# A change to a kernel

A Trainium2 kernel in raw Bass. Each change is traced through the code before it is run; then its result is given, and at the end why.

## The inputs

From the reference program:

~~~python
D_MODEL = 1024
BATCH = 1
SEQ = 256
DEPTH = 2
GRID_W = 64
CTX_LEN = 256
N_MIXERS = 4
MIX_RET, MIX_NAT, MIX_POOL, MIX_SWA = 0, 1, 2, 3
N_RET = len(range(MIX_RET, DEPTH, N_MIXERS))
N_NAT = len(range(MIX_NAT, DEPTH, N_MIXERS))
N_POOL = len(range(MIX_POOL, DEPTH, N_MIXERS))
N_SWA = len(range(MIX_SWA, DEPTH, N_MIXERS))
EPS = 1e-6
NEG_INF = -1e30
ROPE_BASE = 10000.0
FFN_HIDDEN = 2816
RET_HEADS = 4
RET_QK_DIM = D_MODEL // RET_HEADS
RET_V_DIM = 2 * RET_QK_DIM
RET_CHUNK = 128
NAT_HEADS = 16
NAT_HEAD_DIM = D_MODEL // NAT_HEADS
NAT_KH = 8
NAT_KW = 16
POOL_WINDOWS = (2, 4, 8, 16)
POOL_GROUPS = len(POOL_WINDOWS)
POOL_GROUP_DIM = D_MODEL // POOL_GROUPS
SWA_Q_HEADS = 16
SWA_KV_HEADS = 4
SWA_HEAD_DIM = D_MODEL // SWA_Q_HEADS
SWA_WINDOW = 128
SWA_BLOCK = 128
RMS_EPS = 1e-6
Q_BLOCK = 128
NEG_INF_2 = -1e30
T5_BUCKETS = 32
T5_MAX_EXACT = T5_BUCKETS // 2
T5_MAX_DISTANCE = 1024
DIFF_HEADS = 4
DIFF_HEAD_DIM = 64
MOBA_HEADS = 4
MOBA_HEAD_DIM = 128
def setup_inputs(seed=0):
    out = dict(first_inputs(seed))
    for name, value in second_inputs(seed + 1).items():
        if name != "x":
            out[name + "_2"] = value
    return out
def setup_inputs(seed=0):
    import zlib
    import numpy as np
    out = dict(_drawn_inputs(seed))
    spreads = {}
    factors = {'norm_g': 3.723,
     'ret_gn_g': 8.0,
     'nat_rpb': 8.0,
     'mla_q_norm_2': 5.756,
     'mla_kv_norm_2': 2.858}
    for name, (base, spread) in spreads.items():
        noise = np.random.default_rng([zlib.crc32(name.encode()), seed]).standard_normal(out[name].shape)
        drawn = base * np.exp(spread * noise) if base else spread * noise
        out[name] = jnp.asarray(drawn.astype(out[name].dtype))
    for name, factor in factors.items():
        out[name] = (out[name] * factor).astype(out[name].dtype)
    return out
~~~

## The kernel

This version passes the check below. Parts that the changes do not touch are left out, as marked.

~~~python
from contextlib import ExitStack
import numpy as np
import concourse.bass as bass
from concourse import mybir
F32 = mybir.dt.float32
F32R = mybir.dt.float32r
I32 = mybir.dt.int32
ALU = mybir.AluOpType
ACT = mybir.ActivationFunctionType
AX = mybir.AxisListType
P = 128
D = 1024
DC = D // P
T = 256
T2 = 2 * T
# ... lines 16 to 18 left out
FC = FFN // P
FH = FC // 2
WB = 256
BLK = DC * WB
RAW = 4
SPL = 2
RH, NH, DH, MH = 4, 16, 4, 8
NMOD = 72
MOD0 = 12
# ... lines 28 to 72 left out
NVB, NVC = 104, 72
class Gemm:
    def __init__(self, name, kind, groups, x, tok, dst=None, arg=None):
        self.name, self.kind, self.groups, self.x, self.tok = name, kind, groups, x, tok
        self.dst, self.arg = dst, arg
        self.per_group = len(groups[0][1])
def program(nc, A):
    ctx = ExitStack()
    with ctx:
        def sem(name):
            return ctx.enter_context(nc.semaphore(name))
        def keep(name, shape, dt=F32):
            return ctx.enter_context(nc.sbuf_tensor(name, shape, dt))
        raw = [keep(f"raw{i}", [P, BLK]) for i in range(RAW)]
        wh = [keep(f"w_high{i}", [P, BLK], F32R) for i in range(SPL)]
        wl = [keep(f"w_low{i}", [P, BLK], F32R) for i in range(SPL)]
        h = keep("h", [P, DC, T2])
        cst = keep("cst", [P, C_HOT])
        ones = keep("ones", [P, P])
        vecA = keep("vecA", [P, P])
        vecB = keep("vecB", [P, NVB])
        vecC = keep("vecC", [P, NVC])
        mod = keep("mod", [P, 2 * NMOD, 2])
        nsc = keep("nsc", [P, 6, DC, 2])
        half = keep("half", [P, 6, DC, 2])
        zero = keep("zero", [P, 1])
        eps = keep("eps", [P, 1])
        sc = keep("sc", [P, DC, 2])
# ... lines 101 to 105 left out
        std = keep("std", [P, T2])
        rstd = keep("rstd", [P, T2])
        ident = cst[:, C_ID:C_ID + P]
        def first_named(tensors, prefix):
            return [(prefix + n, sh, dt) for n, sh, dt in tensors]
        def scope(tensors):
# ... lines 112 to 135 stand in the diff
             ("hf2", [P, 2, T], F32), ("act_high", [P, 12, T], F32R), ("act_low", [P, 12, T], F32R),
             ("diff_qk_gate", [P, DC, T], F32), ("v2", [P, 2, 512], F32), ("v3", [P, 2, 512], F32),
             ("cq_high", [P, 2, T], F32R), ("cq_low", [P, 2, T], F32R), ("ckv_high", [P, 1, T], F32R),
# ... lines 139 to 141 left out
             + [(n + "2", [s[0], s[1], min(s[2], T)], d) for n, s, d in att_bufs])
        q2, k2 = sig[:, 0:4, :], sig[:, 4:8, :]
        mixed = h[:, :, T:T2]
# ... lines 145 to 147 left out
        out_buf = [rows_of[:, D * t:D * t + D] for t in range(2)]
        yb = mixed
        bank = [ctx.enter_context(nc.psum_tensor(f"gemm{i}", [P, 512], F32)) for i in range(4)]
        aux = [ctx.enter_context(nc.psum_tensor(f"aux{i}", [P, 512], F32)) for i in range(4)]
        rpb_dram = nc.dram_tensor("rpb_padded", [112, 127], F32)
        t5_dram = nc.dram_tensor("t5_by_distance", [8, 512], F32)
        def kview(w, k0, nk, c0, n):
            return w[k0 * P:(k0 + nk) * P, c0:c0 + n].rearrange("(k p) n -> p k n", p=P)
        def A_groups(w, cols, kbs=((0, DC),), c00=0):
            return [([(kview(w, k0, nk, c00 + c, WB), k0, nk, WB) for k0, nk in kbs],
                     [("A", 0, P), ("A", P, P)]) for c in range(0, cols, WB)]
        def B_groups(w, cols, tiles, c00=0):
            return [([(kview(w, 0, DC, c00 + c, WB), 0, DC, WB)],
                     [("B", t, lambda ap: ap) for t in range(tiles)]) for c in range(0, cols, WB)]
        gemms = []
        def add(*a, **k):
            gemms.append(Gemm(*a, **k))
        X = (lambda c: xh[:, c, :], lambda c: xl[:, c, :])
        Hd = (lambda c: hidh[:, c, :], lambda c: hidl[:, c, :])
        def ffn(l, f, tok, j):
            w_in, w_out = A["ffn_w_in"][l, f], A["ffn_w_out"][l, f]
            for s in range(2):
                groups = []
                for g in range(FH):
                    c0 = (s * FH + g) * P
# ... lines 173 to 180 left out
        def ret_out(hh):
            add(f"ret_out{hh}", "resid", A_groups(A["ret_w_out"][0], D, ((4 * hh, 4),)), Rt, (0, T2), arg=1)
        for hh in range(RH):
            add(f"ret_q{hh}", "scaled", A_groups(wr, 256, c00=256 * hh), X, (0, T2),
                dst=lambda i: qk[:, i, :], arg=1.0)
            add(f"ret_k{hh}", "scaled", A_groups(wr, 256, c00=1024 + 256 * hh), X, (0, T2),
                dst=lambda i: qk[:, 2 + i, :], arg=1.0 / 16)
            add(f"ret_v{hh}", "scaled", B_groups(wr, 512, 4, c00=2048 + 512 * hh), X, (0, T2),
                dst=lambda i: vr[:, i % 4, (i // 4) * WB:(i // 4 + 1) * WB], arg=1.0)
            if hh:
                ret_out(hh - 1)
            add(f"ret_g{hh}", "silu", A_groups(wr, 512, c00=4096 + 512 * hh), X, (0, T2),
                dst=lambda i: gr[:, i, :])
# ... lines 194 to 197 left out
        for g in range(4):
            add(f"nat_q{g}", "scaled", A_groups(wn, WB, c00=WB * g), X, (0, T),
                dst=lambda i, g=g: nq[:, 2 * g + i, :], arg=0.125)
            add(f"nat_k{g}", "scaled", A_groups(wn, WB, c00=D + WB * g), X, (0, T2),
                dst=lambda i, g=g: nk[:, 2 * g + i, :], arg=1.0)
            add(f"nat_v{g}", "scaled", B_groups(wn, WB, 4, c00=2 * D + WB * g), X, (0, T2),
                dst=lambda i, g=g: nv[:, i, WB * g:WB * g + WB], arg=1.0)
# ... lines 205 to 209 left out
        for l in range(2):
            w = A["w_in_2"][l]
            for a, (name, s, qb, kb_, vb) in enumerate((("diff", 0.125, q2, k2, v2),
# ... lines 213 to 216 left out
                add(f"{name}_v{l}", "scaled", B_groups(w, 512, 2, c00=o + 1024), Y, L,
                    dst=lambda i, b=vb: b[:, i % 2, (i // 2) * WB:(i // 2 + 1) * WB], arg=1.0)
            add(f"mla_cq{l}", "scaled", A_groups(w, 256, c00=3072), Y, L, dst=lambda i: cq[:, i, :], arg=1.0)
            add(f"mla_ckv{l}", "scaled", [([(kview(w, 0, DC, 3328, 160), 0, DC, 160)],
                                          [("A", 0, P), ("A", 64, 96)])], Y, L,
                dst=lambda i: (ckv[:, :], kpe[64:96, :])[i], arg=1.0)
# ... lines 223 to 227 left out
            add(f"mla_ukv{l}", "scaled", [([(kview(A["mla_w_ukv_2"][l], 0, 1, 0, 1024), 0, 1, 1024)],
                                          [("A", P * i, P) for i in range(MH)] + [("B", t, vcols) for t in range(2)])],
                (lambda c: ckh[:, c, :], lambda c: ckl[:, c, :]), L,
                dst=lambda i: mk[0:64, i, :] if i < MH else mv[:, i - MH, :], arg=1.0)
# ... lines 232 to 236 left out
            for s in range(4):
                add(f"up{l}{s}", "relu2", A_groups(A["w_up_2"][l], D, c00=s * D), Y, L)
                add(f"down{l}{s}", "copy_y", A_groups(A["w_down_2"][l], D, ((s * DC, DC),)),
                    (lambda c, s=s: ah[:, c - s * DC, :], lambda c, s=s: al[:, c - s * DC, :]), L, arg=s)
# ... lines 241 to 243 left out
        for g in gemms:
            G[g.name] = g
            g.n0, g.s0, g.hid0, g.mix0, g.rl0 = chunks, blocks, hids, mixes, relus
            for bl, ch in g.groups:
                chunks += len(ch)
                for i, b in enumerate(bl):
                    block_list.append(b)
                    blocks += 1
                    if i == len(bl) - 1:
# ... lines 253 to 260 left out
            mixes += g.nch if g.kind == "mix" and g.arg else 0
        NB = blocks
        seq = [("m", b) for b in range(MOD0)]
        mod_after = {}
# ... lines 265 to 271 stand in the diff
                seq.append(("m", mod_after[i]))
        slot_of, value_of, counts = {}, {}, [0] * RAW
        for pos, (kind, i) in enumerate(seq):
            two = kind == "w" and len(block_list[i][0].shape) == 4
            counts[pos % RAW] += 32 if two else 16
            slot_of[kind, i], value_of[kind, i] = pos % RAW, counts[pos % RAW]
# ... lines 278 to 283 left out
        def nmod(l, j):
            return dict(scale=lambda c, ts: nsc[:, 3 * l + j, c, ts:ts + 1],
                        bias=lambda c, ts: mod[:, l * NMOD + 24 * j + c, ts:ts + 1])
        def gcol(v, o):
            return dict(scale=lambda c, ts: v[:, o + c:o + c + 1], bias=lambda c, ts: zero[:, 0:1])
        N1 = dict(buf=(xh, xl, xt, sq), nc=DC, dim=D, src=lambda c: h[:, c, :])
        N2 = dict(buf=(yh, yl, yt, sq2), nc=DC, dim=D, src=lambda c: h[:, c, :])
        for l in range(2):
            for j in range(3):
                add_norm(f"n{l}{j}", **N1, tok=T if (l, j) == (1, 2) else T2, how="split", **nmod(l, j),
                         after={(0, 0): "init", (0, 1): "out001", (0, 2): "ret_out3", (1, 0): "out011",
                                (1, 1): "out101", (1, 2): "nat_o"}[l, j])
        add_norm("final", **N1, tok=T, how="assign", **gcol(vecA, VA["final"]), after="out111")
# ... lines 297 to 383 left out
        ret_consts_in = sem("ret_consts_in")
        raw_in = [sem(f"raw_in{i}") for i in range(RAW)]
        chunk_mod = sem("mod_row_in_psum")
# ... lines 387 to 392 stand in the diff
        w_low = sem("w_low_ready")
        block_used = sem("partial_block_used")
        chunk_ready = sem("chunk_ready")
# ... lines 396 to 398 left out
        hid_high = sem("hidden_high_ready")
        hid_low = sem("hidden_low_ready")
# ... lines 401 to 475 left out
        def wait_gemm_out(eng, name):
            wait_chunk_out(eng, G[name].n1 - 2)
            wait_chunk_out(eng, G[name].n1 - 1)
# ... lines 479 to 514 left out
        class Chain:
            def __init__(self, eng, s):
                self.eng, self.s, self.n = eng, s, 0
            def __call__(self, ins):
                self.n += 1
                ins.then_inc(self.s, 1)
# ... lines 521 to 523 left out
        def _(sp):
            sp.dma_start(cst[:, :], A["consts"][:, 0:C_HOT]).then_inc(consts_in, 16)
            for r0, n, i, src in (
# ... lines 527 to 540 left out
                sp.dma_start(vrows[r0:r0 + n, i, :], flat).then_inc(rows_in, 16)
            def load_block(pos):
                slot = pos % RAW
                if pos >= RAW:
                    kind, i = seq[pos - RAW]
                    if kind == "w":
                        sp.wait_ge(w_low, 2 * i + 2)
# ... lines 548 to 554 stand in the diff
                    dst = raw[slot][:, :].rearrange("p (k n) -> p k n", k=DC)
                    sp.dma_start(dst, kview(A["w_mod"][l], 0, DC, c0, WB)).then_inc(raw_in[slot], 16)
                    return
                ap, k0, nk, w = block_list[i]
                if len(ap.shape) == 4:
                    for s in range(2):
                        dst = raw[slot][:, 0:nk * w].rearrange("p (k s n) -> p k s n", k=nk, s=2)[:, :, s, :]
                        sp.dma_start(dst, ap[:, :, s, :]).then_inc(raw_in[slot], 16)
                    return
                dst = raw[slot][:, 0:nk * w].rearrange("p (k n) -> p k n", k=nk)
                sp.dma_start(dst, ap).then_inc(raw_in[slot], 16)
            for b in range(4):
                load_block(b)
            for t in range(4):
                src = A["x"] if t < 2 else A["ctx"]
                sp.dma_start(xrows[:, t, :], src[0, P * (t % 2):P * (t % 2) + P, :]).then_inc(x_in, 16)
            for b in range(4, len(seq)):
                load_block(b)
            for t in range(2):
                sp.wait_ge(out_rows, 4 * (t + 1))
                sp.dma_start(A["out"][0, P * t:P * t + P, :],
                             out_buf[t]).then_inc(out_stored, 16)
# ... lines 577 to 582 stand in the diff
            pool.memset(rpbp[:, :], 0.0).then_inc(pool_ready, 1)
            pool.memset(tab[:, :], 1.0).then_inc(pool_ready, 1)
            pool.wait_ge(pool_ready, 5)
            dsrc = lambda a: bass.AP(a.tensor, a.offset, [[0, P], [1, 4]])
# ... lines 587 to 590 left out
            pool.dma_start(hot[:, :], A["consts"][0:33, C_HOT:C_HOT + 512]).then_inc(small_in, 16)
# ... lines 592 to 595 left out
            pool.wait_ge(t5_row, 1)
            pool.dma_start(t5_dram.ap(), gt5[:, :]).then_inc(t5_out, 16)
            pool.wait_ge(x_turned, 8)
            pool.wait_ge(h_init, 8)
# ... lines 600 to 607 stand in the diff
                    pool.wait_ge(s_ready, atts["nat0"].u0 + 2 * (hd - 2) + 2)
                for r2 in range(2):
                    src = bass.AP(rpb_dram, (7 * hd + 1 - r2) * 127, [[1, 64], [127, 6], [1, 64]])
                    pool.dma_start(tt[64 * r2:64 * r2 + 64, hd % 2, :, :], src).then_inc(tt_in[hd % 2], 16)
# ... lines 612 to 618 left out
        def _(act):
            chain = Chain(act, act_chain)
            split = [0]
            def splits_upto(s):
                while split[0] <= min(s, NB - 1):
                    i = split[0]
                    _, _, nk, w = block_list[i]
                    act.wait_ge(raw_in[slot_of["w", i]], value_of["w", i])
                    if i >= SPL:
                        wait_block_used(act, i - SPL)
                    for a, b in halves(nk, w):
                        act.activation(wh[i % SPL][:, a:b], raw[slot_of["w", i]][:, a:b], ACT.Copy).then_inc(w_high, 1)
# ... lines 631 to 653 left out
            def gemm(name):
# ... lines 655 to 661 left out
                for bl, ch in g.groups:
                    s += len(bl)
                    splits_upto(s)
                    for ci, (o, a0, M) in enumerate(ch):
# ... lines 666 to 669 left out
                        if g.kind == "scaled":
                            if n % 2 == 0:
                                act.wait_ge(chunk_ready, n + 1)
                                dst = g.dst(i)
                                act.activation(dst, scaled_src(g, i, ps, dst), ACT.Copy, scale=g.arg).then_inc(free(n), 1)
                        elif g.kind == "silu":
                            act.wait_ge(chunk_ready, n + 1)
                            act.activation(g.dst(i), ps[:, 0:tok], ACT.Silu).then_inc(free(n), 1)
                        elif g.kind == "sigmoid":
                            act.wait_ge(chunk_ready, n + 1)
                            act.activation(g.dst(i), ps[:, 0:tok], ACT.Sigmoid).then_inc(free(n), 1)
# ... lines 681 to 700 left out
            def attention(name):
# ... lines 702 to 711 left out
                def out_high(t):
# ... lines 713 to 716 left out
                    dst = tile["out"][0] if isinstance(tile["out"], tuple) else tile["out"]
# ... lines 718 to 786 left out
            for hh in range(RH):
# ... lines 788 to 794 left out
                act.activation(dx[:, 1, :], cret[:, C_DIFF:C_DIFF + 384], ACT.Exp, bias=f2, scale=f).then_inc(rd_exp, 1)
# ... lines 796 to 799 left out
                act.activation(dx[:, 0, :], dx[:, 0, :], ACT.Exp).then_inc(rd_exp, 1)
                if hh:
                    for v in range(4):
# ... lines 803 to 805 left out
                        act.activation(oc[:, v, :], aux[(v + 3) % 4][:, :], ACT.Copy).then_inc(r_of, 1)
# ... lines 807 to 817 left out
            for v in range(4):
# ... lines 819 to 821 left out
                act.activation(oc[:, v, :], aux[(v + 3) % 4][:, :], ACT.Copy).then_inc(r_of, 1)
# ... lines 823 to 840 left out
            for l in range(2):
# ... lines 842 to 846 left out
                for hd in range(DH):
# ... lines 848 to 855 left out
                    act.activation(std[:, 0:T], aux[3][:, 0:T], ACT.Sqrt, bias=eps[:, 0:1],
# ... lines 857 to 870 left out
                    run(gemm(f"up{l}{s}"))
                    run(gemm(f"down{l}{s}"))
                norm(f"mlp_post{l}")
        @block.vector
        def _(dve):
            chain = Chain(dve, dve_chain)
            split = [0]
            def splits_upto(s):
                while split[0] <= min(s, NB - 1):
                    i = split[0]
                    _, _, nk, w = block_list[i]
                    for j, (a, b) in enumerate(halves(nk, w)):
                        dve.wait_ge(w_high, 2 * i + j + 1)
                        dve.tensor_tensor(wl[i % SPL][:, a:b], raw[slot_of["w", i]][:, a:b],
                                          wh[i % SPL][:, a:b].bitcast(F32), ALU.subtract).then_inc(w_low, 1)
                    split[0] += 1
            def norm(name):
                N = norms[name]
# ... lines 889 to 895 left out
                if N["how"] != "split":
                    for c in range(N["nc"]):
                        if N["how"] == "assign":
                            dve.scalar_tensor_tensor(out=h[:, c, 0:T], in0=h[:, c, 0:T], scalar=N["scale"](c, 0),
                                                     in1=rstd[:, 0:T], op0=ALU.mult, op1=ALU.mult).then_inc(h_update, 1)
                        else:
                            chain(dve.scalar_tensor_tensor(out=yb[:, c, :], in0=yb[:, c, :], scalar=N["scale"](c, 0),
                                                           in1=rstd[:, 0:T], op0=ALU.mult, op1=ALU.mult))
# ... lines 904 to 913 left out
                for k in range(n):
# ... lines 915 to 918 left out
                    dve.scalar_tensor_tensor(out=x_t[:, p % 4, :], in0=N["src"](c)[:, ts * T:ts * T + T],
                                             scalar=N["scale"](c, ts), in1=rstd[:, ts * T:ts * T + T],
                                             op0=ALU.mult, op1=ALU.mult).then_inc(xt_ready, 1)
# ... lines 922 to 925 left out
            def gemm(name):
                g = G[name]
                n, s = g.n0, g.s0
                t0, t1 = g.tok
                tok = t1 - t0
                if n:
# ... lines 932 to 945 stand in the diff
                            if n % 2:
                                dve.wait_ge(chunk_ready, n + 1)
                                dst = g.dst(i)
                                dve.tensor_scalar(dst, scaled_src(g, i, ps, dst), g.arg, None,
                                                  ALU.mult).then_inc(free(n), 1)
                        elif g.kind == "resid":
                            dve.wait_ge(chunk_ready, n + 1)
                            for ts in range(tok // T):
                                ins = dve.scalar_tensor_tensor(
                                    out=h[:, i, ts * T:ts * T + T], in0=ps[:, ts * T:ts * T + T],
                                    scalar=half[:, g.arg, i, ts:ts + 1], in1=h[:, i, ts * T:ts * T + T],
                                    op0=ALU.mult, op1=ALU.add)
                            ins.then_inc(free(n), 1)
                        elif g.kind == "swiglu":
                            pr = g.hid0 + i // 2
                            if n % 2:
                                dve.wait_ge(chunk_ready, n + 1)
                                dve.wait_ge(even_free, n // 2 + 1)
                                if pr >= 2:
                                    dve.wait_ge(hid_low, pr - 1)
                                dve.tensor_tensor(hf[:, pr % 2, 0:tok], sa[:, pr % 2, 0:tok], ps[:, 0:tok],
                                                  ALU.mult).then_inc(odd_free, 1)
                                dve.wait_ge(hid_high, pr + 1)
                                dve.tensor_tensor(hidl[:, i // 2, 0:tok], hf[:, pr % 2, 0:tok],
                                                  hidh[:, i // 2, 0:tok].bitcast(F32), ALU.subtract).then_inc(hid_low, 1)
                        elif g.kind == "relu2":
                            pr = g.hid0 + i
                            dve.wait_ge(chunk_ready, n + 1)
                            if pr >= 2:
                                dve.wait_ge(hid_low, pr - 1)
                            dve.tensor_scalar(yt[:, pr % 4, :], ps[:, 0:T], 0.0, None, ALU.max).then_inc(free(n), 1)
                            dve.wait_ge(free(n), n // 2 + 1)
                            dve.tensor_tensor(hf2[:, pr % 2, :], yt[:, pr % 4, :], yt[:, pr % 4, :],
                                              ALU.mult).then_inc(hid_f, 1)
                            dve.wait_ge(hid_high, pr + 1)
                            dve.tensor_tensor(al[:, i, :], hf2[:, pr % 2, :], ah[:, i, :].bitcast(F32),
                                              ALU.subtract).then_inc(hid_low, 1)
                        elif g.kind == "mix":
                            m = g.mix0 + i
                            dve.wait_ge(chunk_ready, n + 1)
                            if g.arg == 0:
                                dve.tensor_tensor(mixed[:, i, :], ps[:, 0:T], sig[:, i, :], ALU.mult).then_inc(free(n), 1)
                            else:
                                dve.tensor_tensor(yt[:, m % 4, :], ps[:, 0:T], sig[:, i, :], ALU.mult).then_inc(free(n), 1)
# ... lines 990 to 1007 left out
            def attention(name):
                a = atts[name]
                pe_, pt_, dg_, st_ = a.bufs
                def row_max(j):
# ... lines 1012 to 1019 left out
                    dve.tensor_scalar(st_[:, 0, s8:s8 + 1], st_[:, 2, s8:s8 + 1], -1.0, None, ALU.mult).then_inc(s_max, 1)
                def diagonal(j):
# ... lines 1022 to 1029 left out
                    if co is None:
                        dve.tensor_scalar(dg_[:, u % 2, :], ident, st_[:, 3, s8:s8 + 1], None,
                                          ALU.mult).then_inc(dg_ready, 1)
                    else:
                        dve.tensor_scalar(dg_[:, u % 2, :], ident, st_[:, 3, s8:s8 + 1], lamn[:, co:co + 1],
                                          ALU.mult, ALU.mult).then_inc(dg_ready, 1)
# ... lines 1036 to 1045 left out
                def mask_bias(hd):
                    dve.wait_ge(tt_in[hd % 2], 32 * (hd // 2 + 1))
                    b = tt[:, hd % 2, :, :]
                    m = cst[:, C_MASK:C_MASK + 64]
                    for e in range(6):
                        ins = dve.tensor_tensor(tt[:, hd % 2, e, :], tt[:, hd % 2, e, :], m, ALU.add)
                    ins.then_inc(tt_masked, 1)
# ... lines 1053 to 1067 left out
                    yield 1
                out_low(len(a.tiles) - 2)
                out_low(len(a.tiles) - 1)
            def take_rows(q):
                dve.wait_ge(mod_cols, 4 * q + 4)
# ... lines 1073 to 1078 stand in the diff
                v = vecA if b < 36 else vecB
                c = 2 * (b % 36)
                dve.wait_ge(mod_made, i + 1)
                dve.tensor_tensor(mod[:, 2 * b:2 * b + 2, :], aux[i % 2][:, 0:4].rearrange("p (c v) -> p c v", v=2),
                                  v[:, c:c + 2].unsqueeze(2).to_broadcast([P, 2, 2]), ALU.add).then_inc(mod_taken, 1)
            def coefficients(i):
                m0 = NMOD * (i // 3) + 24 * (i % 3)
                for v in range(2):
                    chain(dve.scalar_tensor_tensor(out=nsc[:, i, :, v], in0=mod[:, m0 + 8:m0 + 16, v], scalar=1.0,
                                                   in1=vecA[:, VA["norm_g"] + 8 * i:VA["norm_g"] + 8 * i + 8],
                                                   op0=ALU.add, op1=ALU.mult))
                dve.tensor_scalar(half[:, i, :, :], mod[:, m0 + 16:m0 + 24, :], 1.0 if i % 3 == 1 else 0.5, None,
                                  ALU.mult).then_inc(coef_ready, 1)
            dve.wait_ge(vec_turned, 3)
            for i, (v, w) in enumerate(((vecA, P), (vecB, NVB), (vecC, NVC))):
                dve.tensor_copy(v[:, :], aux[i][:, 0:w]).then_inc(vec_ready, 1)
# ... lines 1095 to 1097 left out
            dve.tensor_copy(gt5[:, :], aux[3][0:8, :]).then_inc(t5_row, 1)
# ... lines 1099 to 1101 left out
            chain(dve.tensor_scalar(lg[:, 2, :], lg[:, 2, :], -1.0, 1e-30, ALU.add, ALU.max))
            chain(dve.reciprocal(lg[:, 2, :], lg[:, 2, :]))
            chain(dve.tensor_tensor(lg[:, 2, :], lg[:, 2, :], lg[:, 1, :], ALU.mult))
            chain(dve.tensor_tensor(lg[:, 2, :], lg[:, 2, :], lg[:, 3, :], ALU.mult))
            chain(dve.tensor_scalar(lg[:, 0, :], dec[:, :], 0.0, None, ALU.min))
            chain(dve.tensor_tensor(lg[:, 4, :], lg[:, 0, :], lg[:, 2, :], ALU.subtract))
            dve.tensor_scalar(lg[:, 5, :], lg[:, 4, :], float(T), None, ALU.mult).then_inc(lg_ready, 3)
            for l in range(2):
                for k in range(2):
                    chain(dve.tensor_tensor(lamp[:, l, k, :], lamv[:, l, 2 * k, :], lamv[:, l, 2 * k + 1, :], ALU.mult))
            for l in range(2):
                for k in range(2):
                    ins = dve.tensor_reduce(lam[:, 2 * l + k:2 * l + k + 1], lamp[:, l, k, :], AX.X, ALU.add)
                    if l + k < 2:
                        chain(ins)
            ins.then_inc(lam_dots, 1)
# ... lines 1118 to 1124 left out
            dve.wait_ge(mod_out, MOD0 // 4)
# ... lines 1126 to 1139 left out
            dve.wait_ge(mod_taken, 36 - MOD0)
# ... lines 1141 to 1143 left out
            def centre(hh):
                dve.wait_ge(r_mu, hh + 1)
                dve.wait_ge(r_of, 4 * hh + 4)
                for v in range(4):
                    dve.scalar_tensor_tensor(out=oc[:, v, :], in0=aux[0][:, :], scalar=-1.0 / 512, in1=oc[:, v, :],
                                             op0=ALU.mult, op1=ALU.add).then_inc(r_cen, 1)
            def gated(hh):
                dve.wait_ge(r_std, hh + 1)
                chain(dve.reciprocal(rstd[:, :], std[:, :]))
                for v in range(4):
# ... lines 1154 to 1156 left out
                    dve.tensor_tensor(oc[:, v, :], oc[:, v, :], gr[:, v, :], ALU.mult).then_inc(r_gat, 1)
                for v in range(4):
                    dve.wait_ge(r_high, 4 * hh + v + 1)
                    dve.tensor_tensor(ol[:, v, :], oc[:, v, :], oh[:, v, :].bitcast(F32), ALU.subtract).then_inc(r_low, 1)
            norm("n01")
            for hh in range(RH):
                if hh == 0:
                    dve.wait_ge(ret_consts_in, 16)
                dve.tensor_scalar(dxb[:, 0:1], lg[:, 4, 4 + hh:5 + hh], -1.0, None, ALU.mult).then_inc(rd_x, 1)
                dve.wait_ge(rd_x, 4 * hh + 1)
                dve.tensor_scalar(dx[:, 0, :], cret[:, C_DB:C_DB + 384], lg[:, 4, 4 + hh:5 + hh], None,
                                  ALU.mult).then_inc(rd_x, 1)
# ... lines 1169 to 1194 left out
                for k, dd in ((0, 0), (1, 1), (2, 0)):
                    dve.wait_ge(r_score, 3 * hh + k + 1)
                    for jt in range(2):
                        ins = dve.tensor_tensor(att[:, 2 * k + jt, :], aux[k][:, T * jt:T * jt + T],
# ... lines 1199 to 1237 left out
            for l in range(2):
# ... lines 1239 to 1243 left out
                for hd in range(DH):
# ... lines 1245 to 1247 left out
                    dve.scalar_tensor_tensor(out=oraw[:, hd, :], in0=oraw[:, hd, :],
                                             scalar=vecC[:, VC["subln"] + l:VC["subln"] + l + 1],
                                             in1=rstd[:, 0:T], op0=ALU.mult, op1=ALU.mult).then_inc(sub_t, 1)
# ... lines 1251 to 1283 left out
            for t in range(2):
                for k in range(4):
                    dve.wait_ge(out_turned, 4 * t + k + 1)
                    dve.tensor_copy(out_buf[t][:, T * k:T * k + T], aux[k][:, 0:T]).then_inc(out_rows, 1)
        @block.tensor
        def _(pe):
            def norm(name):
# ... lines 1291 to 1293 left out
                for c in range(N["nc"]):
                    i = N["sq0"] + c
                    pe.wait_ge(sq_ready, i + 1)
                    if c == 0 and N["u"]:
                        pe.wait_ge(std_ready, N["u"])
# ... lines 1299 to 1315 stand in the diff
                n, s = g.n0, g.s0
                t0, t1 = g.tok
                seen = set()
                for bl, ch in g.groups:
                    for bi, (_, k0, nk, w) in enumerate(bl):
                        pe.wait_ge(w_low, 2 * s + 2)
                        H, L_ = wh[s % SPL], wl[s % SPL]
                        for ci, (o, a0, a1) in enumerate(ch):
# ... lines 1324 to 1327 left out
                            for k in range(nk):
# ... lines 1329 to 1332 left out
                                first, last = bi == 0 and k == 0, bi == len(bl) - 1 and k == nk - 1
                                xhi, xlo = g.x[0](kc), g.x[1](kc)
                                if o == "A":
                                    c0 = k * w + a0
                                    hi, lo = H[:, c0:c0 + a1], L_[:, c0:c0 + a1]
                                    out = ps[0:a1, 0:t1 - t0]
                                    trio = ((hi, xhi[:, t0:t1]), (hi, xlo[:, t0:t1]), (lo, xhi[:, t0:t1]))
                                else:
                                    hi, lo = a1(H[:, k * w:k * w + w]), a1(L_[:, k * w:k * w + w])
                                    nn = w if w == WB else 512
                                    out = ps[:, 0:nn]
                                    q0 = P * a0
                                    trio = ((xhi[:, q0:q0 + P], hi), (xhi[:, q0:q0 + P], lo), (xlo[:, q0:q0 + P], hi))
                                for j, (l_, r_) in enumerate(trio):
                                    ins = pe.matmul(out, l_, r_, start=first and j == 0, stop=last and j == 2)
                            if bi == len(bl) - 1:
# ... lines 1349 to 1356 stand in the diff
            def normed(name):
                N = norms[name]
                per = N["tok"] // T
                return lambda kc: pe.wait_ge(x_low, N["p0"] + per * (kc + 1))
            def attention(name, after):
# ... lines 1362 to 1366 left out
                def scores(j):
# ... lines 1368 to 1376 left out
                    b0, b1, bias = un["bias"]
                    pe.matmul(aux[u % 2][:, 0:k], un["qk"][0], un["qk"][1], start=True, stop=True,
                              skip_group_check=True)
                    pe.matmul(aux[u % 2][:, b0:b1], order_of[name[:3]], bias, start=False, stop=True,
                              skip_group_check=True).then_inc(s_ready, 1)
                def turn(j):
# ... lines 1383 to 1387 left out
                    if i == nu - 1:
                        if a.t0 + t >= 1:
                            pe.wait_ge(pt_out, a.t0 + t)
                        for kt in range(tile["keys"] // P):
                            for q in range(nu):
                                uq = u - nu + 1 + q
                                ins = pe.matmul(aux[2][:, P * kt:P * kt + P], pe_[:, uq % 2, P * kt:P * kt + P],
                                                dg_[:, uq % 2, :], start=q == 0, stop=q == nu - 1)
                        ins.then_inc(p_used, nu)
                def values(t):
# ... lines 1398 to 1405 left out
                    for kt in range(nkt):
                        ins = pe.matmul(aux[3][r0:r1, 0:P], tile["v"](kt), pt_[:, tg % 2, P * kt:P * kt + P],
                                        start=kt == 0, stop=kt == nkt - 1)
                    ins.then_inc(o_ready, 1)
# ... lines 1410 to 1422 left out
            for i, w in enumerate((P, NVB, NVC)):
                pe.transpose(aux[i][:, 0:w], vrows[0:w, i, :], ident[0:w, 0:w]).then_inc(vec_turned, 1)
            pe.wait_ge(c_silu, 2)
            def mod_turn(b):
# ... lines 1427 to 1430 left out
                for j in range(2):
                    o = 4 * (b % 4) + 2 * j
                    ins = pe.matmul(aux[q % 2][:, o:o + 2], mrow[:, b % 4, P * j:P * j + P], ident[0:2, 0:2],
                                    start=True, stop=True)
                ins.then_inc(mod_cols, 1)
            def mod_rows(b):
                pe.wait_ge(raw_in[b % RAW], value_of["m", b])
                if b >= 4:
                    pe.wait_ge(mod_row, b - 3)
                for k in range(DC):
                    ins = pe.matmul(bank[b % 4][0:2, 0:WB], sc[:, k, :], raw[b % RAW][:, WB * k:WB * k + WB],
# ... lines 1442 to 1454 left out
            for c in range(DC):
# ... lines 1456 to 1459 left out
                for t in range(4):
                    ins = pe.transpose(aux[c % 4][:, P * t:P * t + P], xrows[:, t, P * c:P * c + P], ident)
# ... lines 1462 to 1479 left out
            def mean(hh):
                for v in range(4):
                    pe.wait_ge(r_of, 4 * hh + (v + 1 if v else 2))
                    ins = pe.matmul(aux[0][:, :], ones[:, :], oc[:, v, :], start=v == 0, stop=v == 3)
# ... lines 1484 to 1488 left out
            def ret_out(hh):
                run(gemm(f"ret_out{hh}", lambda kc: pe.wait_ge(r_low, kc + 1)))
            for hh in range(RH):
# ... lines 1492 to 1502 left out
                for k in range(3):
# ... lines 1504 to 1507 left out
                    for jt in range(2):
                        for d in range(2):
                            kk = qr[:, 2 + d, P * jt:P * jt + P] if k == 0 else qk[:, 2 + d, T + P * jt:T + P * jt + P]
                            qq = qk[:, d, T:T2] if k == 2 else qr[:, d, :]
                            ins = pe.matmul(aux[k][:, T * jt:T * jt + T], kk, qq, start=d == 0, stop=d == 1)
# ... lines 1513 to 1516 left out
                for v in range(4):
                    ps = aux[(v + 3) % 4]
                    for q in range(2):
                        js = ((0, 0), (1, 1), (2, 2), (3, 3)) if q == 0 else ((2, 4), (3, 5))
                        for x, (vt, at) in enumerate(js):
                            ins = pe.matmul(ps[:, T * q:T * q + T], vr[:, vt, P * v:P * v + P], att[:, at, :],
# ... lines 1523 to 1587 left out
            for t in range(2):
                for k in range(4):
                    if t:
                        pe.wait_ge(out_rows, k + 1)
                    for c in range(2):
                        ins = pe.transpose(aux[k][:, P * c:P * c + P], h[:, 2 * k + c, P * t:P * t + P], ident)
# ... lines 1594 to 1612 left out
~~~

## The check

Each version is built for the chip and then run in the instruction-level simulator with its race detector on. The run must end, and the outputs must be finite and agree with the reference within bounds. A version can fail by a data race, a semaphore race, a deadlock, NaN or inf, wrong values, a read of memory that it has not written, or a refusal by the build. The simulator fills memory that was never written with NaN and refuses most reads of bytes that still belong to an earlier tile.

## Change 1, to the kernel above

~~~diff
--- before.py
+++ after.py
@@ -112,24 +112,25 @@
             with ExitStack() as s:
                 return [s.enter_context(nc.sbuf_tensor(n, sh, dt)) for n, sh, dt in tensors]
         first = [("xh", [P, DC, T2], F32R), ("xl", [P, DC, T2], F32R), ("xt", [P, 4, T], F32),
-                 ("sq", [P, 2, T2], F32), ("hf", [P, 2, T2], F32)]
-        xh, xl, xt, sq, hf, hidh, hidl = scope(
-            first + [("hid_high", [P, FH, T2], F32R), ("hid_low", [P, FH, T2], F32R)])
+                 ("sq", [P, 2, T2], F32), ("hf", [P, 2, T2], F32),
+                 ("macc", [P, 2, 2, WB], F32)]
+        xh, xl, xt, sq, hf, macc, hidh, hidl, mprod = scope(
+            first + [("hid_high", [P, FH, T2], F32R), ("hid_low", [P, FH, T2], F32R), ("mprod", [P, 2, WB], F32)])
         sa = sq
         xrows = scope(first_named(first, "i_") + [("pad0", [P, 11 * T2], F32), ("xrows", [P, 4, D], F32), ("vrows", [P, 3, P], F32),
                                ("lamv", [P, 2, 4, 64], F32), ("lamp", [P, 2, 2, 64], F32), ("rpbp", [112, 127], F32),
                                ("gt5", [8, 512], F32), ("tab", [33, 8], F32),
-                               ("hot", [33, 512], F32), ("mrow", [2, 4, WB], F32)])[6:]
+                               ("hot", [33, 512], F32), ("mrow", [2, 4, WB], F32)])[7:]
         xrows, vrows, lamv, lamp, rpbp, gt5, tab, hot, mrow = xrows
         oh, ol, cret, qk, qr, vr, gr, att, oc, dx = scope(first_named(first, "r_") + [
             ("ret_high", [P, 4, T2], F32R), ("ret_low", [P, 4, T2], F32R), ("cret", [P, C_RET], F32),
             ("qk", [P, 4, T2], F32), ("qr", [P, 4, T], F32), ("vr", [P, 4, T2], F32), ("gr", [P, 4, T2], F32),
-            ("att", [P, 6, T], F32), ("oc", [P, 4, T2], F32), ("dx", [P, 3, 384], F32)])[5:]
+            ("att", [P, 6, T], F32), ("oc", [P, 4, T2], F32), ("dx", [P, 3, 384], F32)])[6:]
         att_bufs = [("pexp", [P, 2, 512], F32), ("ptr", [P, 2, 512], F32), ("dg", [P, 2, P], F32),
                     ("stat", [P, 4, 8], F32)]
         nah, nal, nq, nk, nv, tt, pexp, ptr, dg, stat = scope(first_named(first, "n_") + [
             ("nat_high", [P, DC, T], F32R), ("nat_low", [P, DC, T], F32R), ("nq", [P, DC, T], F32),
-            ("nk", [P, DC, T2], F32), ("nv", [P, 4, D], F32), ("tt", [P, 2, 6, 64], F32)] + att_bufs)[5:]
+            ("nk", [P, DC, T2], F32), ("nv", [P, 4, D], F32), ("tt", [P, 2, 6, 64], F32)] + att_bufs)[6:]
         (yh, yl, yt, sq2, hf2, ah, al, sig, v2, v3, cqh, cql, ckh, ckl, mq, mk, mv, t5, ang, po, oraw,
          pexp2, ptr2, dg2, stat2) = scope([
              ("yh", [P, DC, T], F32R), ("yl", [P, DC, T], F32R), ("yt", [P, 4, T], F32), ("sq2", [P, 2, T], F32),
@@ -265,7 +266,7 @@
         spans = ((G["in000"].s0, G["ret_q0"].s0, MOD0, 36), (G["in010"].s0, G["in100"].s0, 36, 72))
         for w0, w1, m0, m1 in spans:
             for m in range(m0, m1):
-                mod_after[w0 + (m - m0) * (w1 - w0) // (m1 - m0)] = m
+                mod_after[w0 + (m - m0) * (w1 - w0 - 2) // (m1 - m0)] = m
         for i in range(NB):
             seq.append(("w", i))
             if i in mod_after:
@@ -387,6 +388,9 @@
         mod_row = sem("mod_row")
         mod_cols = sem("mod_cols")
         mod_out = sem("mod_out")
+        mod_prod = sem("mod_products")
+        mod_ctx = sem("mod_ctx_sums")
+        mod_lat = sem("mod_latent_sums")
         mod_made = sem("mod_made")
         mod_taken = sem("mod_taken")
         w_high = sem("w_high_ready")
@@ -548,7 +552,8 @@
                     elif i < MOD0:
                         sp.wait_ge(chunk_mod, i + 1)
                     else:
-                        sp.wait_ge(mod_made, i - MOD0 + 1)
+                        sp.wait_ge(mod_ctx, (DC - 1) * (i - MOD0 + 1))
+                        sp.wait_ge(mod_lat, i - MOD0 + 1)
                 kind, i = seq[pos]
                 if kind == "m":
                     l, c0 = i // 36, (i % 36) * WB
@@ -577,6 +582,31 @@
             sp.wait_ge(out_stored, 32)
         @block.gpsimd
         def _(pool):
+            def mod_range(b0, b1):
+                for b in range(b0, b1):
+                    i = b - MOD0
+                    slot = slot_of["m", b]
+                    pool.wait_ge(raw_in[slot], value_of["m", b])
+                    if i >= 2:
+                        pool.wait_ge(mod_made, i - 1)
+                    acc = macc[:, i % 2, 1, :]
+                    def product(k):
+                        p = (DC - 1) * i + k - 1
+                        if k and p >= 2:
+                            pool.wait_ge(mod_ctx, p - 1)
+                        dst = mprod[:, p % 2, :] if k else acc
+                        pool.tensor_scalar(dst, raw[slot][:, WB * k:WB * k + WB], sc[:, k, 1:2], None,
+                                           ALU.mult).then_inc(mod_prod, 1)
+                    product(0)
+                    product(1)
+                    for k in range(1, DC):
+                        p = (DC - 1) * i + k - 1
+                        pool.wait_ge(mod_prod, DC * i + k + 1)
+                        if k > 1:
+                            pool.wait_ge(mod_ctx, p)
+                        pool.tensor_tensor(acc, acc, mprod[:, p % 2, :], ALU.add).then_inc(mod_ctx, 1)
+                        if k + 1 < DC:
+                            product(k + 1)
             pool.memset(ones[:, :], 1.0).then_inc(pool_ready, 1)
             pool.memset(zero[:, :], 0.0).then_inc(pool_ready, 1)
             pool.memset(eps[:, :], EPS).then_inc(pool_ready, 1)
@@ -600,8 +630,11 @@
             pool.wait_ge(coef_ready, 1)
             pool.wait_ge(t5_out, 16)
             pool.wait_ge(rpb_out, 16)
+            mod_range(MOD0, 36)
             wait_gemm_out(pool, "out001")
             pool.dma_start(cret[:, :], A["ret_consts"]).then_inc(ret_consts_in, 16)
+            wait_gemm_out(pool, f"ret_out{RH - 1}")
+            mod_range(36, 72)
             wait_gemm_out(pool, "out101")
             for hd in range(NH):
                 if hd >= 2:
@@ -932,14 +965,18 @@
                     wait_chunk_out(dve, n - 2)
                     wait_chunk_out(dve, n - 1)
                 for bl, ch in g.groups:
-                    for e in range(s, s + len(bl)):
-                        if e - 1 in mod_after and mod_after[e - 1] not in taken:
-                            take_mod(mod_after[e - 1])
+                    here = range(s, s + len(bl))
                     s += len(bl)
                     splits_upto(s)
+                    for e in here:
+                        if e - 3 in mod_after and mod_after[e - 3] not in taken:
+                            take_mod(mod_after[e - 3])
                     for ci, (o, a0, M) in enumerate(ch):
                         if ci == len(ch) - 1:
                             splits_upto(s + 1)
+                            for e in here:
+                                if e in mod_after:
+                                    sum_mod(mod_after[e])
                         i = n - g.n0
                         ps = bank[n % 4]
                         if g.kind == "scaled":
@@ -1073,6 +1110,20 @@
                 dve.tensor_copy(mod[:, 8 * q:8 * q + 8, :],
                                 aux[q % 2][:, 0:16].rearrange("p (c v) -> p c v", v=2)).then_inc(mod_out, 1)
             taken = set()
+            def sum_mod(b):
+                i = b - MOD0
+                slot = slot_of["m", b]
+                dve.wait_ge(raw_in[slot], value_of["m", b])
+                if i >= 2:
+                    dve.wait_ge(mod_made, i - 1)
+                acc = macc[:, i % 2, 0, :]
+                chain(dve.tensor_scalar(acc, raw[slot][:, 0:WB], sc[:, 0, 0:1], None, ALU.mult))
+                for k in range(1, DC):
+                    ins = dve.scalar_tensor_tensor(out=acc, in0=raw[slot][:, WB * k:WB * k + WB], scalar=sc[:, k, 0:1],
+                                                   in1=acc, op0=ALU.mult, op1=ALU.add)
+                    if k < DC - 1:
+                        chain(ins)
+                ins.then_inc(mod_lat, 1)
             def take_mod(b):
                 i = b - MOD0
                 taken.add(b)
@@ -1299,17 +1350,17 @@
                     ins = pe.matmul(aux[3][:, 0:tok], ones[:, :], s_q[:, i % 2, 0:tok], start=c == 0,
                                     stop=c == N["nc"] - 1)
                     ins.then_inc(sq_used, 1)
-            def mod_chunks(b):
+            def add_partitions(b):
                 i = b - MOD0
-                slot = slot_of["m", b]
-                pe.wait_ge(raw_in[slot], value_of["m", b])
+                pe.wait_ge(mod_ctx, (DC - 1) * (i + 1))
+                pe.wait_ge(mod_lat, i + 1)
                 if i >= 2:
                     pe.wait_ge(mod_taken, i - 1)
                 for c in range(2):
-                    for k in range(DC):
-                        c0 = WB * k + P * c
-                        ins = pe.matmul(aux[i % 2][:, 2 * c:2 * c + 2], raw[slot][:, c0:c0 + P], sc[:, k, :],
-                                        start=k == 0, stop=k == DC - 1)
+                    for v in range(2):
+                        o = 2 * c + v
+                        ins = pe.matmul(aux[i % 2][:, o:o + 1], macc[:, i % 2, v, P * c:P * c + P], ones[:, 0:1],
+                                        start=True, stop=True)
                 ins.then_inc(mod_made, 1)
             def gemm(name, x_waits=None):
                 g = G[name]
@@ -1349,8 +1400,8 @@
                                 ins.then_inc(chunk_ready, 1)
                         if bi < len(bl) - 1:
                             ins.then_inc(block_used, 1)
-                        if s in mod_after:
-                            mod_chunks(mod_after[s])
+                        if s - 2 in mod_after:
+                            add_partitions(mod_after[s - 2])
                         s += 1
                     n += len(ch)
                     yield 1
~~~

### Trace

1. The hunks in order:
- Scopes: `macc` [P,2,2,WB] (4 KiB) joins `first`, and `mprod` [P,2,WB] (2 KiB) goes after `hid_low`. The slices [6:], [5:] become [7:], [6:].
- `mod_after`: the spread uses `w1 - w0 - 2`.
- Semaphores: `mod_prod`, `mod_ctx` and `mod_lat` are new.
- SP: a raw slot holding a late "m" block is reloaded after `mod_ctx` and `mod_lat`, no longer after `mod_made`.
- Pool: `mod_range(12,36)` and `mod_range(36,72)` are new. They read `raw` and `sc`, and write `mprod` and `macc[:, i%2, 1]`.
- DVE gemm: splits now come before takes, takes move to `e - 3`, and `sum_mod` comes after `splits_upto(s + 1)` at a group's last chunk.
- DVE: `sum_mod` writes `macc[:, i%2, 0]`.
- PE: `add_partitions` replaces `mod_chunks` and contracts `macc` with `ones` into aux[i%2]. It is called at `s - 2`.

2. Memory of `mprod`. From the start of `hid_low` it covers bytes 22528 to 24576. In the "i_" scope `pad0` is 22528 B, equal to `hid_high`, so the following tensors start where `hid_low` does. `gt5` sits near 21500-23548, `tab` near 23548, `hot` near 23580-25628, and `mrow` after that. Does Pool overwrite live bytes? It has waited for `t5_row` (so PE has used `hot` and `tab`) and for `t5_out` 16 (so the DMA has read `gt5`). `mrow` lies above 24576. The first range is clean. The second range starts after `ret_out3` has come out, and that depends on all the retention reads. `macc` lies in reserved bytes in each `first_named` scope.

3. Pool arithmetic, i=0. Products 0 and 1 take `mod_prod` to 2. At k=1 the wait is `DC*0+1+1`=2, then the add takes `mod_ctx` to 1. product(2) has p=1 and no WAR wait. At k=2 the waits are 3 and `mod_ctx`>=1. product(3) has p=2 and waits `mod_ctx`>=1, which covers the reader of slot 0. At k=7 `mod_ctx` becomes 7, matching SP's `(DC-1)*(i+1)`. SBUF operands and an fp32 [P,1] scalar raise no rule against them. Every dependent pair has a wait, as the GPSIMD page of the Trainium skill asks where cores could differ.

4. PE: the four one-column fp32 matmuls each have start and stop, on disjoint columns, so clearing the bank's bits loses nothing, since none accumulates. `mod_taken` i-1 guards the bank. `macc` reuse waits for `mod_made` i-1 on both writers. This is ordered.

5. The ring of raw slots. RAW=4, and SP loads `seq` strictly in order. The load at pos waits for the use of pos-4. An m block counts as used only when DVE's `sum_mod` has raised `mod_lat`. Can DVE wait for a load that stands behind its own unsummed block?

First an "in" group, which has one block. FH=11, and one group holds block e. At its last chunk s=e+1, so `splits_upto(e+2)` runs before `sum_mod(m_e)`. In the densest spacing (w_e, m_e, w_{e+1}, m_{e+1}, w_{e+2}) block m_e is at q and w_{e+2} at q+3. The load of w_{e+2} needs only q-1, which is w_e, already split. m_{e+1} at q+2 needs m_{e-1}, summed one group earlier. This passes, with Pool needing `mod_made` from PE after block e-1 at most.

6. Now an "out" group. It contracts FH=11 chunks with WB=256 columns, and 11*256=2816 exceeds BLK=2048, so one block cannot hold it. It therefore needs at least two blocks (the exact `kbs` are in left-out lines; `block_used`, "partial_block_used", serves such groups). Taking two, there are 4 groups and 8 blocks per half, and W=2*(11+8)=38.

First span, 24 m blocks: keys are floor(36j/24) = 0,1,3,4,6,7,9,10,12,13,15,16,... from w0. out000 has blocks 11-18 in groups (11,12), (13,14), (15,16), (17,18).

Group (11,12): at the last chunk s=13 and `splits_upto(14)` runs. After m@12 come w13, m@13, w14, so w14 is at +3 and does not need m@12. It passes.

Group (13,14): s=15. The order is m@13 (q), w14 (q+1), w15 (q+2), m@15 (q+3), w16 (q+4). At ci=1 DVE runs `splits_upto(s + 1)` = up to 16, before the `sum_mod` loop. It waits for `w_high` of block 16. ACT waits for `raw_in` of w16. SP, before loading pos q+4, looks at `seq[pos - RAW]` = m@13 and runs `sp.wait_ge(mod_lat, i - MOD0 + 1)`. That increment comes only from `sum_mod` of m@13, which stands behind this split on the DVE queue.

7. Could something break that circle? Block 16 has not been split earlier: the group's opening call was `splits_upto(15)`. `sum_mod` is called nowhere else in the printed lines, and blocks 13 and 14 are both in `here` of this very group. Other engines cannot raise `mod_lat`. In the previous code the slot was freed by `mod_made`, which PE raised right after block 13, independent of DVE's position. The circle DVE -> ACT -> SP -> DVE is closed on every schedule.

8. Does it rest on the exact counts? The second span has 36 m blocks over W-2=36 places, so every block up to w0+35 has an m after it. Group (e,e+1): m_e at q, w_{e+1}, m_{e+1}, w_{e+2} at q+3, m_{e+2} at q+4 needing m_e, and w_{e+3} behind it. `splits_upto(e+3)` precedes `sum_mod(m_e)`, so it sticks there too. The result is robust to a different split of the 11 chunks.

9. Remaining: the last take of the second span falls at w0+38, the first block of in100. Whether the rest is flushed earlier is in left-out lines; the `taken` set suggests a flush. It lies after the stop in any case.

10. Weighing: memory, Pool counts and PSUM use close. The order of `splits_upto(s + 1)` before `sum_mod` in two-block groups makes a certain circular wait in out000, early in the run, before any output. The forecast is a deadlock.

Verdict before the run: it deadlocks (chance of passing: 5 in 100).

### Result

The version deadlocked.

~~~text
DeadlockException: Deadlock detected!
simulate(): machine quiescent with 7 timeline(s) still parked — deadlock:
  Core 0: SP waits for DVE, DVE waits for ACT, ACT waits for SP.
  Core 0: SP is stuck at I-167 (DMACopy, kernel.py:570): mod_latent_sums (Sem115) is 9 and must be >= 10. DVE I-8265 (TensorScalarPtr, kernel.py:1122) would add 1, but comes 10 instructions after I-8246, where DVE is stuck; 50 more instructions would add to it.
  Core 0: DVE is stuck at I-8246 (TensorTensor, kernel.py:917): w_high_ready (Sem118) is 32 and must be >= 33. ACT I-3641 (Activation, kernel.py:663) would add 1, but comes 1 instruction after I-3640, where ACT is stuck; 687 more instructions would add to it.
  Core 0: ACT is stuck at I-3640 (EventSemaphore, just before kernel.py:663): raw_in3 (Sem108) is 176 and must be >= 192. SP I-167 (DMACopy, kernel.py:570) would add 16, but SP is stuck at it; 112 more instructions would add to it.
  Core 0: PL is stuck at I-1526 (EventSemaphore, just before kernel.py:598): raw_in0 (Sem105) is 208 and must be >= 224. SP I-169 (DMACopy, kernel.py:561) would add 16, but comes 1 instruction after I-167, where SP is stuck; 122 more instructions would add to it.
  Core 0: PE is stuck at I-16143 (EventSemaphore, just before kernel.py:1362): mod_latent_sums (Sem115) is 9 and must be >= 10. DVE I-8265 (TensorScalarPtr, kernel.py:1122) would add 1, but comes 10 instructions after I-8246, where DVE is stuck; 50 more instructions would add to it.
~~~

## Trying a fix

Step 6 found it. On DVE, `w_high_ready` 33 is 2*16+1, the split of block 16. On SP, `mod_latent_sums` 10 is `sum_mod` of the m block with i=9, keyed 36*9//24 = 13. The sums have to stand ahead of `splits_upto(s + 1)`.

~~~diff
--- before.py
+++ after.py
@@ -974,8 +974,8 @@
                     for ci, (o, a0, M) in enumerate(ch):
                         if ci == len(ch) - 1:
-                            splits_upto(s + 1)
                             for e in here:
                                 if e in mod_after:
                                     sum_mod(mod_after[e])
+                            splits_upto(s + 1)
                         i = n - g.n0
                         ps = bank[n % 4]
~~~

For a group (e, e+1) the sums need m_e and m_{e+1} loaded; the latter's slot was held by m_{e-1}, summed one group before. `mod_made` for m_{e-1} comes from PE after block e+1, already split. So the circle opens, in one-block groups too. The main risk is the last take of the second span at w0+38, which rests on a likely flush in left-out lines; a hidden race is a smaller one. Chance of passing: 75 in 100.

The patched version passed the check.

The run confirms that summing before `splits_upto(s + 1)` cures the hang; the patched version was not run on a chip. On DVE that split now stands behind the sums of its own group. In the forecast, "the latter's slot was held by m_{e-1}" holds only at dense spacing: group (13,14) has no m block after w14, and the slot of its only one, m@13, was held by w11, already split. "a likely flush in left-out lines" was a guess, and the pass does not show how the last take is made.

## Why change 1 failed

The deciding rule, from the code and the message, is that an in-order queue must not wait for a load which needs that queue's own later increment. Before the change the slot was freed by `mod_made`, and what PE needed from DVE for it, splits and takes among it, stood earlier in DVE's queue. The circle consists of semaphore waits alone, so a chip would hang too (not run).

The trace in hindsight. Step 6 decided it; its group, block and m block are those of the message.

Step 7 is false in "independent of DVE's position": in the old code PE also ran `pe.wait_ge(mod_taken, i - 1)`, a DVE increment, 8 for i=9. The old spread was floor(38j/24), so i=9 stood after w14, not w13, and "right after block 13" is false too: PE raised its `mod_made` after block 14. The eighth take, of the i=7 block keyed to w11 there (w10 in the new spread), came at block 12 in DVE's group (11,12), already past, which is what protected the old order.

Step 6 took two blocks per out group from left-out `kbs`, and the result bears that out. Step 2 inferred `hot` and `tab` reads from left-out lines. The patched version keeps the `macc` and `mprod` layout and the one-column matmuls, and its pass speaks for both in the simulator. Step 9's late take stays as it was; the flush it suspects remains unseen.

To carry over. When the release of a load-ring slot moves to another engine, list what that engine waits for before the new increment, and check at the widest group's lookahead whether any of it needs a load that reuses the same slot or that stands behind such a load in the loading queue.
